# A change to a kernel

A Trainium2 kernel in Tile. Each change is traced through the code before it is run; then its result is given, and at the end why.

## The inputs

From the reference program:

~~~python
D_MODEL = 1024
BATCH = 1
SEQ = 2048
DEPTH = 1
MIX_WIDTH = D_MODEL
ATTN_HEAD_DIM = 64
ATTN_WIDTH = MIX_WIDTH // 2
ATTN_HEADS = ATTN_WIDTH // ATTN_HEAD_DIM
ATTN_KV_HEADS = ATTN_HEADS // 4
ATTN_KV_WIDTH = ATTN_KV_HEADS * ATTN_HEAD_DIM
WINDOW = 128
ATTN_BLOCK = 128
HGRN_KEY_DIM = 128
HGRN_WIDTH = MIX_WIDTH - ATTN_WIDTH
HGRN_HEADS = HGRN_WIDTH // HGRN_KEY_DIM
HGRN_VAL_DIM = HGRN_WIDTH // HGRN_HEADS
HGRN_KEY_WIDTH = HGRN_HEADS * HGRN_KEY_DIM
CHUNK = 64
IN_SPLITS = (ATTN_WIDTH, ATTN_KV_WIDTH, ATTN_KV_WIDTH, HGRN_KEY_WIDTH, HGRN_KEY_WIDTH, HGRN_WIDTH, HGRN_WIDTH)
IN_COLS = sum(IN_SPLITS)
IN_OFFSETS = tuple(int(s) for s in np.cumsum(IN_SPLITS)[:-1])
D_FF = ((8 * D_MODEL) // 3 + 255) // 256 * 256
CONV_WIDTH = 3
N_MOD = 6
EPS = 1e-6
kernel_name = "hymba_style_swa_sink_hgrn2_convffn_adaln"
_drawn_inputs = setup_inputs
def setup_inputs(seed: int = 0) -> dict:
    key = jax.random.key(seed)
    ks = jax.random.split(key, 18)
    f32 = jnp.float32
    def normal(k, shape, scale):
        return jax.random.normal(k, shape, f32) * scale
    def gain(k, shape):
        return 1.0 + 0.05 * jax.random.normal(k, shape, f32)
    return {
        "x": normal(ks[0], (BATCH, SEQ, D_MODEL), 1.0),
        "c": normal(ks[1], (BATCH, D_MODEL), 1.0),
        "ada_w": normal(ks[2], (DEPTH, D_MODEL, N_MOD * D_MODEL), 0.5 * D_MODEL ** -0.5),
        "ada_b": normal(ks[3], (DEPTH, N_MOD * D_MODEL), 0.02),
        "mix_norm_g": gain(ks[4], (DEPTH, D_MODEL)),
        "w_in": normal(ks[5], (DEPTH, D_MODEL, IN_COLS), D_MODEL ** -0.5),
        "b_in": normal(ks[6], (DEPTH, IN_COLS), 0.02),
        "attn_sinks": normal(ks[7], (DEPTH, ATTN_HEADS), 0.5),
        "attn_out_g": gain(ks[8], (DEPTH, ATTN_WIDTH)),
        "hgrn_lb_logits": normal(ks[9], (DEPTH + 1, HGRN_KEY_WIDTH), 0.5),
        "hgrn_out_g": gain(ks[10], (DEPTH, HGRN_WIDTH)),
        "w_out": normal(ks[11], (DEPTH, MIX_WIDTH, D_MODEL), MIX_WIDTH ** -0.5),
        "ffn_norm_g": gain(ks[12], (DEPTH, D_MODEL)),
        "w_up": normal(ks[13], (DEPTH, D_MODEL, 2 * D_FF), D_MODEL ** -0.5),
        "conv_w": normal(ks[14], (DEPTH, CONV_WIDTH, D_FF), CONV_WIDTH ** -0.5),
        "conv_b": normal(ks[15], (DEPTH, D_FF), 0.02),
        "w_down": normal(ks[16], (DEPTH, D_FF, D_MODEL), D_FF ** -0.5),
        "final_norm_g": gain(ks[17], (D_MODEL,)),
    }
def setup_inputs(seed=0):
    import zlib
    import numpy as np
    out = dict(_drawn_inputs(seed))
    spreads = {}
    factors = {'mix_norm_g': 4.266,
     'b_in': 4.078,
     'attn_sinks': 200.0,
     'attn_out_g': 25.741,
     'hgrn_lb_logits': 8.0,
     'hgrn_out_g': 7.74,
     'ffn_norm_g': 4.108,
     'conv_b': 26.143}
    for name, (base, spread) in spreads.items():
        noise = np.random.default_rng([zlib.crc32(name.encode()), seed]).standard_normal(out[name].shape)
        drawn = base * np.exp(spread * noise) if base else spread * noise
        out[name] = __import__('jax').numpy.asarray(drawn.astype(out[name].dtype))
    for name, factor in factors.items():
        out[name] = (out[name] * factor).astype(out[name].dtype)
    return out
~~~

## The kernel

This version passes the check below. Parts that the changes do not touch are left out, as marked.

~~~python
from contextlib import ExitStack
import concourse.bass as bass
import concourse.tile as tile
from concourse import mybir
from concourse.masks import make_identity
from concourse._compat import with_exitstack
F32 = mybir.dt.float32
F32R = mybir.dt.float32r
I32 = mybir.dt.int32
U32 = mybir.dt.uint32
AF = mybir.ActivationFunctionType
ALU = mybir.AluOpType
# ... lines 13 to 15 left out
P = 128
D = 1024
KT = D // P
T = 2048
NB = T // P
EPS = 1e-6
GT = 512
NG = T // GT
BPG = GT // P
HT = 1024
FF = 2816
NFF = FF // P
NEG = -1.0e30
@with_exitstack
def kernel_body(ctx, tc, x, c, ada_w, ada_b, mix_norm_g, w_in, b_in, attn_sinks, attn_out_g,
                             hgrn_lb_logits, hgrn_out_g, w_out, ffn_norm_g, w_up, conv_w, conv_b, w_down,
                             final_norm_g, out):
    nc = tc.nc
    V, S, G, TE, SY = nc.vector, nc.scalar, nc.gpsimd, nc.tensor, nc.sync
    x_v, out_v = x[0], out[0]
    ada_v = ada_w[0].rearrange("(k p) n -> p k n", p=P)
    win_v = w_in[0].rearrange("(k p) n -> p k n", p=P)
    wout_v = w_out[0].rearrange("(k p) n -> p k n", p=P)
    wup_v = w_up[0].rearrange("(k p) n -> p k n", p=P)
    wdn_v = w_down[0]
# ... lines 41 to 47 stand in the diff
        return psp.tile([P, 512], F32, tag=tag, bufs=BANKS[tag], name=name)
    turn = [0]
# ... lines 50 to 56 stand in the diff
    def w_raw(shape, nm):
        return wp.tile(shape, F32, tag="wraw", name=f"{nm}r")
    ident = const.tile([P, P], F32, name="ident")
    make_identity(nc, ident)
    ones = const.tile([P, 2], F32, name="ones")
    V.memset(ones, 1.0)
    mhalf = const.tile([P, 8], F32, name="mhalf")
    V.memset(mhalf, -0.5)
    cols = const.tile([P, 208], F32, name="cols")
    names = {}
    def load_rows(eng, dst, specs, base):
        r = 0
        for nm, src, n, view in specs:
            d = dst[r:r + n, :]
            if view is not None:
                d = d.rearrange("r (g e) -> r g e", g=2)
            eng.dma_start(out=d, in_=src)
# ... lines 74 to 78 left out
    def col(nm, i=0, n=1):
        o = names[nm] + i
        return cols[:, o:o + n]
    modc = const.tile([P, 48], F32, name="modc")
    abm = const.tile([P, 4, KT], F32, name="abm")
    def mod_piece(raw, t, ps, eng):
        if eng is TE:
            n, rhs = KT, cond
        else:
            eng.tensor_tensor(out=raw, in0=raw, in1=cond.unsqueeze(2).broadcast_to([P, KT, P]), op=ALU.mult)
            for n in (4, 2):
                eng.tensor_tensor(out=raw[:, 0:n, :], in0=raw[:, 0:n, :], in1=raw[:, n:2 * n, :], op=ALU.add)
            rhs = ones
        for k in range(n):
            TE.matmul(ps[:, 0:1], lhsT=raw[:, k, :], rhs=rhs[:, k:k + 1], start=k == 0, stop=k == n - 1)
        V.tensor_tensor(out=modc[:, t:t + 1], in0=ps[:, 0:1], in1=col("ada_b", t), op=ALU.add)
    def mod_ab(slot, gname, shift0, scale0, k0, n):
        ks_ = slice(k0, k0 + n)
        V.scalar_tensor_tensor(out=abm[:, slot, ks_], in0=modc[:, scale0 + k0:scale0 + k0 + n], scalar=1.0,
                               in1=col(gname, k0, n), op0=ALU.add, op1=ALU.mult)
        V.tensor_copy(out=abm[:, slot + 1, ks_], in_=modc[:, shift0 + k0:shift0 + k0 + n])
    def rstd_of(pool, ss, n, width, nm):
        v = pool.tile([P, n], F32, tag="rs_v", bufs=4, name=f"rv_{nm}")
        G.tensor_scalar(out=v, in0=ss, scalar1=1.0 / width, scalar2=EPS, op0=ALU.mult, op1=ALU.add)
        r = pool.tile([P, n], F32, tag="rs_r", bufs=4, name=f"rr_{nm}")
        G.tensor_tensor(out=r, in0=v, in1=mhalf[:, 0:n], op=ALU.pow)
        return r
    def split(src, hi, lo, hi_eng=None, lo_eng=None):
        if hi_eng is V:
            V.tensor_copy(out=hi, in_=src)
        else:
            S.activation(hi, src, AF.Copy)
        (lo_eng or V).tensor_tensor(out=lo, in0=src, in1=hi.bitcast(F32), op=ALU.subtract)
    def norm_rows(pool, xt, nm, tag, bufs):
        ss = pool.tile([P, 2], F32, tag="ss", bufs=4, name=f"ss_{nm}")
        for i in range(2):
            junk = pool.tile([P, 512], F32, tag=tag, bufs=bufs, name=f"junk_{nm}_{i}")
            S.activation(junk, xt[:, i * 512:(i + 1) * 512], AF.Square, accum_out=ss[:, i:i + 1])
        V.tensor_tensor(out=ss[:, 0:1], in0=ss[:, 0:1], in1=ss[:, 1:2], op=ALU.add)
        return rstd_of(pool, ss[:, 0:1], 1, D, nm)
    def modulate_k(pool, xn, slot, k, hhi, hlo, nm, tag, bufs, ps, hi_eng=None):
        for b in range(BPG):
            TE.transpose(ps[:, b * P:(b + 1) * P], xn[b][:, k * P:(k + 1) * P], ident)
        hf = pool.tile([P, GT], F32, tag=tag, bufs=bufs, name=f"hf_{nm}_{k}")
        S.activation(hf, ps, AF.Identity, scale=abm[:, slot, k:k + 1], bias=abm[:, slot + 1, k:k + 1])
        split(hf, hhi[:, k, :], hlo[:, k, :], hi_eng)
    def mm3(ps, lh, ll, rh, rl, first, last):
        TE.matmul(ps, lhsT=lh, rhs=rh, start=first, stop=False)
# ... lines 127 to 132 stand in the diff
        su = setup.enter_context(tc.tile_pool(name="su", bufs=1))
        rA = su.tile([P, P], F32, name="rA")
        rc = su.tile([KT, P], F32, name="rc")
        SY.dma_start(out=rc, in_=rows_of(c[0]))
        nA = load_rows(S, rA, [
            ("ada_b", rows_of(ada_b[0]), 48, None),
            ("mix_g", rows_of(mix_norm_g[0]), 8, None),
            ("b_in", rows_of(b_in[0]), 22, None),
        ], 0)
        psC = bank("rowsC", "tp")
        TE.transpose(psC[:, 0:KT], rc, ident[0:KT, 0:KT])
        cond = const.tile([P, KT], F32, name="cond")
        S.activation(cond, psC[:, 0:KT], AF.Sigmoid)
        V.tensor_tensor(out=cond, in0=psC[:, 0:KT], in1=cond, op=ALU.mult)
        xs = []
        ada0 = {}
        def load_x(b):
            t = mt.tile([P, D], F32, tag="x", bufs=4, name=f"x_{b}")
            SY.dma_start(out=t, in_=x_v[b * P:(b + 1) * P, :])
            return t
        def load_ada0(t):
            ada0[t] = su.tile([P, KT, P], F32, tag="ada0", bufs=8, name=f"ada0_{t}")
            SY.dma_start(out=ada0[t], in_=ada_v[:, :, t * P:(t + 1) * P])
        xs += [load_x(b) for b in range(BPG)]
        load_ada0(KT)
        load_ada0(0)
        psA = bank("rowsA", "tp")
        TE.transpose(psA[:, 0:nA], rA[0:nA, :], ident[0:nA, 0:nA])
        V.tensor_copy(out=cols[:, 0:nA], in_=psA[:, 0:nA])
        def norm_x(t, b):
            r = norm_rows(mt, t, f"x{b}", "ln", 3)
            if b < BPG:
                S.activation(t, t, AF.Copy, scale=r)
            else:
                V.tensor_scalar(out=t, in0=t, scalar1=r, scalar2=None, op0=ALU.mult)
        def new_h(nm):
            return (hp_.tile([P, KT, GT], F32R, tag="hhi", name=f"hhi_{nm}"),
                    hp_.tile([P, KT, GT], F32R, tag="hlo", name=f"hlo_{nm}"))
# ... lines 171 to 176 left out
        def load_wi(pp, nm):
            c0 = 1792 + pp * 256
            ws = []
# ... lines 180 to 186 left out
        def load_wq(pp, nm):
            ws = [w_tiles([P, KT, P], f"{nm}_{jj}") for jj in range(2)]
            for q in range(2):
# ... lines 190 to 194 left out
                for jj in range(2):
                    wh, wl = (t[:, kq, :].rearrange("p k (g e) -> p k g e", g=2) for t in ws[jj])
                    split(r[:, :, :, jj * 64:(jj + 1) * 64], wh, wl)
            return ws
        units = []
        for g in range(NG):
            def add(key, fn, a):
                units.append(((g,) + key, fn, a, f"w{g}_" + "_".join(str(e) for e in key)))
# ... lines 203 to 273 left out
        V.tensor_copy(out=cols[:, nA:nA + nB], in_=psB[:, 0:nB])
        lbt = su.tile([P, 4, 4], F32, name="lbt")
        V.tensor_tensor(out=lbt[:, 0, :], in0=col("lb", 0, 4), in1=col("lb", 4, 4), op=ALU.max)
        V.tensor_tensor(out=lbt[:, 1, :], in0=col("lb", 0, 4), in1=lbt[:, 0, :], op=ALU.subtract)
        V.tensor_tensor(out=lbt[:, 2, :], in0=col("lb", 4, 4), in1=lbt[:, 0, :], op=ALU.subtract)
        S.activation(lbt[:, 1:3, :], lbt[:, 1:3, :], AF.Exp)
        V.tensor_tensor(out=lbt[:, 2, :], in0=lbt[:, 1, :], in1=lbt[:, 2, :], op=ALU.add)
        V.reciprocal(out=lbt[:, 2, :], in_=lbt[:, 2, :])
        lbc = m1.tile([P, 4], F32, name="lbc")
        V.tensor_tensor(out=lbc, in0=lbt[:, 1, :], in1=lbt[:, 2, :], op=ALU.mult)
        omc = m1.tile([P, 4], F32, name="omc")
        V.tensor_scalar(out=omc, in0=lbc, scalar1=-1.0, scalar2=1.0, op0=ALU.mult, op1=ALU.add)
        sink = m1.tile([P, 8], F32, name="sink")
        SY.dma_start(out=sink, in_=attn_sinks[0].partition_broadcast(P))
        nsink = m1.tile([P, 8], F32, name="nsink")
        V.tensor_scalar(out=nsink, in0=sink, scalar1=-1.0, scalar2=None, op0=ALU.mult)
        bi_bc = m1.tile([P, 512], F32, name="bi_bc")
        SY.dma_start(out=bi_bc, in_=b_in[0, 1792:2304].partition_broadcast(P))
        ip = su.tile([P, P], I32, name="ip")
        G.iota(ip, pattern=[[0, P]], base=0, channel_multiplier=1)
        it = su.tile([P, P], I32, name="it")
        G.iota(it, pattern=[[1, P]], base=0, channel_multiplier=0)
        ix = su.tile([P, P], I32, name="ix")
        V.tensor_tensor(out=ix, in0=ip, in1=it, op=ALU.bitwise_xor)
        fx = su.tile([P, P], F32, name="fx")
        V.tensor_copy(out=fx, in_=ix)
        fp = su.tile([P, P], F32, name="fp")
        V.tensor_copy(out=fp, in_=ip)
        ft = su.tile([P, P], F32, name="ft")
        V.tensor_copy(out=ft, in_=it)
        mc_q = m1.tile([P, P], U32, name="mc_q")
        V.tensor_tensor(out=mc_q, in0=ft, in1=fp, op=ALU.is_le)
        mc_s = m1.tile([P, P], F32, name="mc_s")
        V.tensor_tensor(out=mc_s, in0=fp, in1=ft, op=ALU.is_le)
        mp_s = m1.tile([P, P], F32, name="mp_s")
        V.tensor_tensor(out=mp_s, in0=fp, in1=ft, op=ALU.is_gt)
        up_s = su.tile([P, P], F32, name="up_s")
        V.tensor_tensor(out=up_s, in0=ft, in1=fp, op=ALU.is_gt)
        lev = {}
        for h in (1, 2, 4, 8, 16):
            t1 = su.tile([P, P], F32, name=f"lvt{h}")
            V.scalar_tensor_tensor(out=t1, in0=fx, scalar=float(h), in1=up_s, op0=ALU.is_ge, op1=ALU.mult)
            lev[h] = m1.tile([P, P], U32, name=f"lev{h}")
            V.scalar_tensor_tensor(out=lev[h], in0=fx, scalar=float(2 * h), in1=t1, op0=ALU.is_lt, op1=ALU.mult)
        def bc4(m):
            return m.unsqueeze(1).broadcast_to([P, 4, P])
        setup.close()
        mt2 = mx.enter_context(tc.tile_pool(name="mt2", bufs=2, reuse_waits="tile"))
# ... lines 322 to 324 left out
        def mod_end():
            for k in range(KT):
                mod_ab(2, "ffn_g", 24, 32, k, 1)
            gp = bank("gates_t", "tp")
            TE.transpose(gp[0:8, 0:P], modc[:, 16:24], ident)
            TE.transpose(gp[0:8, P:2 * P], modc[:, 40:48], ident)
            grow = m1.tile([8, 2, P], F32, name="grow")
            V.tensor_copy(out=grow, in_=gp[0:8, 0:2 * P].rearrange("p (a b) -> p a b", a=2))
# ... lines 333 to 339 stand in the diff
                    t = defer.pop(0)
                    raw = mt2.tile([P, KT, P], F32, tag="ada", bufs=1, name=f"ada_{t}")
                    SY.dma_start(out=raw, in_=ada_v[:, :, t * P:(t + 1) * P])
                    mod_piece(raw, t, bank(f"mod_ps{t}", "tp"), V)
                    if not defer:
                        mod_end()
            def proj(w, name):
                ps = bank(name, "mm")
                for k in range(KT):
                    mm3(ps, w[0][:, k, :], w[1][:, k, :], hhi[:, k, :], hlo[:, k, :], k == 0, k == KT - 1)
                return ps
            def proj_i():
                i_tok = mt.tile([P, BPG, 512], F32, tag="i_tok", bufs=1, name=f"itok_{g}")
                for pp in range(2):
                    ws = weights(g, "i", pp)
                    for bp in range(2):
                        ps = bank(f"ps_i{g}_{pp}_{bp}", "mm").rearrange("p (a b) -> p a b", a=2)
                        for bb in range(2):
                            b = 2 * bp + bb
                            bs = slice(b * P, (b + 1) * P)
                            for k in range(KT):
                                wh, wl = (t[:, k % 4, :] for t in ws[k // 4])
                                mm3(ps[:, bb, :], hhi[:, k, bs], hlo[:, k, bs], wh, wl, k == 0, k == KT - 1)
                        cs = slice(pp * 256, (pp + 1) * 256)
                        V.tensor_tensor(out=i_tok[:, 2 * bp:2 * bp + 2, cs], in0=ps,
                                        in1=bi_bc[:, cs].unsqueeze(1).broadcast_to([P, 2, 256]), op=ALU.add)
                return i_tok
            def proj_attn():
                ps = proj(weights(g, "k", 0), f"ps_k{g}")
                kT = mt2.tile([P, GT], F32, tag="kT", name=f"kT_{g}")
                S.activation(kT, ps, AF.Identity, bias=col("b_in", 4))
                ps = proj(weights(g, "v", 0), f"ps_v{g}")
                vT = mt.tile([P, GT], F32, tag="vT", bufs=1, name=f"vT_{g}")
                S.activation(vT, ps, AF.Identity, bias=col("b_in", 5))
                ps = bank(f"vtp_{g}", "tp")
                for b in range(BPG):
# ... lines 376 to 379 left out
                for pp in range(2):
                    ws = weights(g, "qp", pp)
# ... lines 382 to 388 left out
            def attention(qT, kT, v_tok):
                st_, cm, osbs = {}, {}, {}
                def scores(u):
                    b, kvg = divmod(u, 2)
                    gb = g * BPG + b
                    bs = slice(b * P, (b + 1) * P)
                    hp = slice(kvg * 64, kvg * 64 + 64)
# ... lines 396 to 411 left out
                    st = mt2.tile([P, 5, 4], F32, tag="st", bufs=4, name=f"st_{nm}")
# ... lines 413 to 424 left out
                def values(u):
                    b, kvg = divmod(u, 2)
                    gb = g * BPG + b
                    hp = slice(kvg * 64, kvg * 64 + 64)
                    hs = slice(kvg * 4, kvg * 4 + 4)
                    nm = f"{gb}_{kvg}"
                    pst = bank(f"pT_{nm}", "at")
                    for j in range(4):
                        TE.transpose(pst[:, j * P:(j + 1) * P], cm[u][:, j, :], ident)
                    pst = pst.rearrange("p (a b) -> p a b", a=4)
                    pc = mt2.tile([P, 4, P], F32, tag="pc", name=f"pc_{nm}")
                    V.tensor_tensor(out=pc, in0=pst, in1=bc4(mc_s), op=ALU.mult)
                    if gb > 0:
                        pp_ = mt2.tile([P, 4, P], F32, tag="pp", name=f"pp_{nm}")
                        V.tensor_tensor(out=pp_, in0=pst, in1=bc4(mp_s), op=ALU.mult)
                        vp = vk_prev[0] if b == 0 else v_tok[:, b - 1, :]
                    ops = bank(f"att_o{nm}", "at")[:, 0:256].rearrange("p (h e) -> p h e", e=64)
                    for j in range(4):
                        TE.matmul(ops[:, j, :], lhsT=pc[:, j, :], rhs=v_tok[:, b, hp], start=True, stop=gb == 0)
                        if gb > 0:
                            TE.matmul(ops[:, j, :], lhsT=pp_[:, j, :], rhs=vp[:, hp], start=False, stop=True)
                    if kvg == 0:
                        osbs[b] = mt2.tile([P, 8, 64], F32, tag="osb", name=f"osb_{gb}")
                    V.tensor_tensor(out=osbs[b][:, hs, :], in0=ops,
                                    in1=st_[u][:, 4, :].unsqueeze(2).broadcast_to([P, 4, 64]), op=ALU.mult)
                def finish(b):
                    gb = g * BPG + b
                    osf = osbs[b].rearrange("p h e -> p (h e)")
                    sqa = mt2.tile([P, 512], F32, tag="sqa", bufs=1, name=f"sqa_{gb}")
                    ss = mt2.tile([P, 1], F32, tag="ss", bufs=4, name=f"ssa_{gb}")
                    S.activation(sqa, osf, AF.Square, accum_out=ss)
                    r = rstd_of(mt2, ss, 1, 512, f"a{gb}")
                    V.tensor_scalar(out=osf, in0=osf, scalar1=r, scalar2=None, op0=ALU.mult)
                    pst = bank(f"att_t{gb}", "at")
                    for k in range(4):
                        TE.transpose(pst[:, k * P:(k + 1) * P], osf[:, k * P:(k + 1) * P], ident)
# ... lines 461 to 468 stand in the diff
                    if u + 1 < n:
                        scores(u + 1)
                    values(u)
                    if u % 2 == 0 and u > 0:
                        finish(u // 2 - 1)
                finish(BPG - 1)
                vk_prev[:] = [v_tok[:, BPG - 1, :], kT[:, GT - P:GT]]
            qs, ks, fs, ats, on, kts, tots = {}, {}, {}, {}, {}, {}, {}
            def gate_mul(pool, ps, bcol, tag, bufs, nm):
                a = pool.tile([P, GT], F32, tag=tag, bufs=bufs, name=f"a_{nm}")
                S.activation(a, ps, AF.Identity, bias=bcol)
                sg = mt.tile([P, GT], F32, tag="sg", bufs=2, name=f"s_{nm}")
                S.activation(sg, ps, AF.Sigmoid, bias=bcol)
                G.tensor_tensor(out=a, in0=a, in1=sg, op=ALU.mult)
                return a
            def hg_q(h, ps):
                qs[h] = gate_mul(mt, ps, col("b_in", 6 + h), "q", 4, f"q{g}_{h}")
            def hg_f(h, ps):
                f = mt.tile([P, GT], F32, tag="f", name=f"f_{g}_{h}")
                S.activation(f, ps, AF.Sigmoid, bias=col("b_in", 10 + h))
                V.tensor_scalar(out=f, in0=f, scalar1=omc[:, h:h + 1], scalar2=lbc[:, h:h + 1], op0=ALU.mult,
                                op1=ALU.add)
                k = mt.tile([P, GT], F32, tag="K", bufs=2, name=f"K_{g}_{h}")
                V.tensor_scalar(out=k, in0=f, scalar1=-1.0, scalar2=1.0, op0=ALU.mult, op1=ALU.add)
                fs[h], ks[h] = f, k
            def hg_scores(hs_):
# ... lines 495 to 497 left out
                def full(h, label):
                    ps = bank(f"lv_{g}_{h}_{label}", "hg")
                    for cc in range(4):
                        cs = slice(cc * P, (cc + 1) * P)
                        TE.matmul(ps[:, cs], lhsT=ks[h][:, cs], rhs=qs[h][:, cs], start=True, stop=True)
# ... lines 503 to 507 left out
                while w <= 64:
                    ns = GT // (2 * w)
                    for h in hs_:
                        q, k, at = qs[h], ks[h], ats[h]
# ... lines 512 to 538 left out
                for h in hs_:
                    pst = bank(f"ktp_{g}_{h}", "hg")
                    for cc in range(4):
                        cs = slice(cc * P, (cc + 1) * P)
                        TE.transpose(pst[:, cs], ks[h][:, cs], ident)
                    kts[h] = mt.tile([P, 4, P], F32, tag="KT", name=f"KT_{g}_{h}")
                    S.activation(kts[h], pst.rearrange("p (a b) -> p a b", a=4), AF.Copy)
            def hg_state(hs_):
                st_in = {}
                for h in hs_:
                    nm = f"{g}_{h}"
                    hc = slice(h * P, (h + 1) * P)
                    ups = bank(f"U_{nm}", "hg").rearrange("p (a b) -> p a b", a=4)
                    for cc in range(4):
                        TE.matmul(ups[:, cc, :], lhsT=kts[h][:, cc, :], rhs=i_tok[:, cc, hc], start=True, stop=True)
# ... lines 554 to 556 left out
                    for cc in range(4):
                        dst = car if cc == 3 else mid[:, cc, :]
                        if st_in[h][cc] is None:
                            V.tensor_copy(out=dst, in_=ups[:, cc, :])
                        else:
                            V.scalar_tensor_tensor(out=dst, in0=st_in[h][cc], scalar=tots[h][:, cc:cc + 1],
                                                   in1=ups[:, cc, :], op0=ALU.mult, op1=ALU.add)
                    scar[h] = car
                for h in hs_:
                    nm = f"{g}_{h}"
                    hc = slice(h * P, (h + 1) * P)
                    ops = bank(f"ho_{nm}", "hg").rearrange("p (a b) -> p a b", a=4)
                    for cc in range(4):
                        cs = slice(cc * P, (cc + 1) * P)
                        s_in = st_in[h][cc]
                        TE.matmul(ops[:, cc, :], lhsT=ats[h][:, cc, :], rhs=i_tok[:, cc, hc], start=True,
                                  stop=s_in is None)
                        if s_in is not None:
                            TE.matmul(ops[:, cc, :], lhsT=qs[h][:, cs], rhs=s_in, start=False, stop=True)
                    on[h] = mt2.tile([P, 4, P], F32, tag="on", bufs=4, name=f"on_{nm}")
                    S.activation(on[h], ops, AF.Square)
                    ss = mt.tile([P, 4], F32, tag="ss4", bufs=4, name=f"ssh_{nm}")
                    V.tensor_reduce(out=ss, in_=on[h], axis=AX.X, op=ALU.add)
                    r = rstd_of(mt, ss, 4, P, f"h{nm}")
                    V.tensor_tensor(out=on[h], in0=ops, in1=r.unsqueeze(2).broadcast_to([P, 4, P]), op=ALU.mult)
            def hg_out(h, ps):
                nm = f"{g}_{h}"
                gt = gate_mul(mt2, ps, col("b_in", 18 + h), "gt", 2, f"g{nm}")
                pst = bank(f"otp_{nm}", "tp")
# ... lines 586 to 592 stand in the diff
                hg_q(0, ps0[0])
                hg_q(1, ps0[1])
                hg_f(0, ps0[2])
                hg_f(1, ps0[3])
            else:
                for h in range(2):
                    proj_h(hg_q, h, "hq")
                    proj_h(hg_f, h, "hf")
            if g + 1 < NG:
                xs = [load_x((g + 1) * BPG + b) for b in range(BPG)]
                for b in range(BPG):
                    norm_x(xs[b], (g + 1) * BPG + b)
            weights(g, "i", 0, ahead=1)
# ... lines 606 to 608 left out
            for h in range(2, 4):
                proj_h(hg_q, h, "hq")
                after()
                proj_h(hg_f, h, "hf")
# ... lines 613 to 619 left out
            weights(g, "hg", 0)
            attention(*qkv)
            for h in range(4):
                proj_h(hg_out, h, "hg")
                after()
            if g + 1 < NG:
                hh = new_h(f"{g + 1}")
# ... lines 627 to 795 stand in the diff
def kernel(**inputs):
    import numpy as _np
    import concourse.bacc as _bacc
    import concourse.tile as _tile
    from concourse import mybir as _mybir
    from concourse.bass_utils import run_bass_kernel_spmd as _run
    nc = _bacc.Bacc("TRN2", target_bir_lowering=False, num_devices=1)
    arrays, args = {}, []
    for name in _INS:
        a = _np.ascontiguousarray(inputs[name])
        arrays[f"in_{name}_dram"] = a
        args.append(nc.dram_tensor(f"in_{name}_dram", a.shape, _mybir.dt.from_np(a.dtype), kind="ExternalInput").ap())
    for i, (shape, dtype) in enumerate(_OUTS):
        dt = _mybir.dt.from_np(_np.dtype(dtype))
        args.append(nc.dram_tensor(f"out_{i}_dram", shape, dt, kind="ExternalOutput").ap())
# ... lines 811 to 813 left out
    got = tuple(r.results[0][f"out_{i}_dram"] for i in range(len(_OUTS)))
    return got[0]
~~~

## The check

Each version is built for the chip and then run in the instruction-level simulator with its race detector on. The run must end, and the outputs must be finite and agree with the reference within bounds. A version can fail by a data race, a semaphore race, a deadlock, NaN or inf, wrong values, a read of memory that it has not written, or a refusal by the build. The simulator fills memory that was never written with NaN and refuses most reads of bytes that still belong to an earlier tile. Tile gives a tile its slot at its first write; tiles of one tag take their slots in the order in which the code first writes them, while other ready work may be reordered; a deadlock over slots is found when the kernel is built.

## Change 1, to the kernel above

~~~diff
--- before.py
+++ after.py
@@ -41,7 +41,10 @@
     const = ctx.enter_context(tc.tile_pool(name="const", bufs=1))
     dram = ctx.enter_context(tc.tile_pool(name="dram", bufs=1, space=DRAM))
     psp = ctx.enter_context(tc.tile_pool(name="psp", bufs=1, space=PSUM))
-    mix_d = [dram.tile([D, HT], F32, name=f"mix_d{i}") for i in range(T // HT)]
+    mix_d = [dram.tile([P, BPG, KT, P], F32, name=f"mix_d{i}") for i in range(NG)]
+    x1_d = [dram.tile([P, D], F32, name=f"x1_d{i}") for i in range(NB)]
+    h2_d = [dram.tile([P, KT, HT], F32, name=f"h2_d{i}") for i in range(T // HT)]
+    act_d = [[dram.tile([P, HT], F32, name=f"act_d{i}_{ff}") for ff in range(NFF)] for i in range(T // HT)]
     mod_d = dram.tile([16, P], F32, name="mod_d")
     BANKS = {"mm": 3, "hg": 2, "at": 2, "tp": 1}
     def bank(name, tag):
@@ -50,7 +53,6 @@
     def spare(name, tags=("hg", "hg", "at", "at")):
         turn[0] += 1
         return bank(name, tags[turn[0] % len(tags)])
-    hp_ = ctx.enter_context(tc.tile_pool(name="hp", bufs=1))
     wp = ctx.enter_context(tc.tile_pool(name="wp", bufs=3))
     def w_tiles(shape, nm):
         return (wp.tile(shape, F32R, tag="whi", name=f"{nm}h"), wp.tile(shape, F32R, tag="wlo", name=f"{nm}l"))
@@ -127,6 +129,7 @@
         TE.matmul(ps, lhsT=lh, rhs=rl, start=False, stop=False)
         TE.matmul(ps, lhsT=ll, rhs=rh, start=False, stop=last)
     with ExitStack() as mx:
+        hp_ = mx.enter_context(tc.tile_pool(name="hp", bufs=1))
         mt = mx.enter_context(tc.tile_pool(name="mt", bufs=2))
         m1 = mx.enter_context(tc.tile_pool(name="m1", bufs=1))
         setup = ExitStack()
@@ -333,7 +336,6 @@
             for i in range(2):
                 SY.dma_start(out=mod_d[8 * i:8 * i + 8, :], in_=grow[:, i, :])
         for g in range(NG):
-            lb0 = (g % 2) * GT
             hhi, hlo = hh
             def after():
                 if defer:
@@ -461,8 +463,7 @@
                     mo = mt2.tile([P, 4, P], F32, tag="mo", name=f"mo_{gb}")
                     V.tensor_tensor(out=mo, in0=pst.rearrange("p (a b) -> p a b", a=4),
                                     in1=col("ag", 0, 4).unsqueeze(2).broadcast_to([P, 4, P]), op=ALU.mult)
-                    SY.dma_start(out=mix_d[g // 2][0:512, lb0 + b * P:lb0 + (b + 1) * P]
-                                 .rearrange("(k p) t -> p k t", p=P), in_=mo)
+                    SY.dma_start(out=mix_d[g][:, b, 0:4, :], in_=mo)
                 n = 2 * BPG
                 scores(0)
                 for u in range(n):
@@ -586,7 +587,7 @@
                 for cc in range(4):
                     TE.transpose(pst[:, cc * P:(cc + 1) * P], on[h][:, cc, :], ident)
                 V.scalar_tensor_tensor(out=gt, in0=pst, scalar=col("hg", h), in1=gt, op0=ALU.mult, op1=ALU.mult)
-                SY.dma_start(out=mix_d[g // 2][512 + h * P:512 + (h + 1) * P, lb0:lb0 + GT], in_=gt)
+                SY.dma_start(out=mix_d[g][:, :, 4 + h, :], in_=gt.rearrange("p (b t) -> p b t", b=BPG))
             def proj_h(fn, h, nm):
                 fn(h, proj(weights(g, nm, h), f"ps_{nm}{g}_{h}"))
             if g == 0:
@@ -627,169 +628,280 @@
                 for k in range(KT):
                     modulate_k(mt, xs, 0, k, hh[0], hh[1], f"h{g + 1}", "ln", 3, bank(f"tp{g + 1}_{k}", "tp"), V)
         assert not defer
-    f1 = ctx.enter_context(tc.tile_pool(name="f1", bufs=1, reuse_waits="tile"))
-    ft_ = ctx.enter_context(tc.tile_pool(name="ft", bufs=2, reuse_waits="tile"))
+    ta = ctx.enter_context(tc.tile_pool(name="ta", bufs=1, reuse_waits="tile"))
+    tb = ctx.enter_context(tc.tile_pool(name="tb", bufs=1, reuse_waits="tile"))
+    sp = ctx.enter_context(tc.tile_pool(name="sp", bufs=1, reuse_waits="tile"))
+    gp_ = ctx.enter_context(tc.tile_pool(name="gp", bufs=1, reuse_waits="tile"))
+    wk = ctx.enter_context(tc.tile_pool(name="wk", bufs=1, reuse_waits="tile"))
     mod_f = mod_d.rearrange("r e -> (r e)")
-    gate_f = None
-    def chunk_tiles(ch, nm):
-        pool, sfx = (hp_, "") if ch == 0 else (f1, "2")
-        return (pool.tile([P, KT, GT], F32R, tag="hhi" + sfx, name=f"{nm}h"),
-                pool.tile([P, KT, GT], F32R, tag="hlo" + sfx, name=f"{nm}l"))
-    def load_wout(hf_, pc_):
-        cs = slice(pc_ * 256, (pc_ + 1) * 256)
-        ws = []
+    KH = KT // 2
+    ring = ("mm", "hg", "at", "mm", "hg", "at", "mm")
+    def acc(name):
+        turn[0] += 1
+        return bank(name, ring[turn[0] % len(ring)])
+    def w4(name, dt=F32, n=D):
+        return wk.tile([P, n], dt, tag="w4", bufs=6, name=name)
+    def w2(name):
+        return wk.tile([P, GT], F32, tag="w2", bufs=2, name=name)
+    def t_block(i, nm):
+        pool = ta if i < 3 else tb
+        return (pool.tile([P, KH, GT], F32R, tag=f"T{i}h", name=f"{nm}h"),
+                pool.tile([P, KH, GT], F32R, tag=f"T{i}l", name=f"{nm}l"))
+    def s_tile(nm):
+        return sp.tile([P, 2, KH * P], F32, tag="s", name=nm)
+    def flat(t):
+        return t.rearrange("p k t -> p (k t)")
+    def load_gate(i):
+        t = gp_.tile([P, D], F32, tag="gate", name=f"gate{i}")
+        SY.dma_start(out=t, in_=mod_f[i * D:(i + 1) * D].partition_broadcast(P))
+        return t
+    def load_wout(nh, kh):
+        w = t_block(3 + 2 * nh + kh, f"wo{nh}{kh}")
         for q in range(2):
-            nm = f"wo{hf_}_{pc_}_{q}"
-            r = w_raw([P, 4, 256], nm)
-            SY.dma_start(out=r, in_=wout_v[:, 4 * q:4 * q + 4, cs])
-            G.tensor_tensor(out=r, in0=r, in1=gate_m[:, cs].unsqueeze(1).broadcast_to([P, 4, 256]), op=ALU.mult)
-            w = w_tiles([P, 4, 256], nm)
-            split(r, w[0], w[1])
-            ws.append(w)
-        return ws
-    def load_mix(hf_, ch):
-        t = chunk_tiles(ch, f"m{hf_}_{ch}")
-        for k in range(0, KT, 2):
-            m = w_raw([P, 2, GT], f"mr_{hf_}_{ch}_{k}")
-            SY.dma_start(out=m, in_=mix_d[hf_][k * P:(k + 2) * P, ch * GT:(ch + 1) * GT]
-                         .rearrange("(a p) t -> p a t", p=P))
-            split(m, t[0][:, k:k + 2, :], t[1][:, k:k + 2, :], lo_eng=G if k % 4 else V)
-        return t
-    def load_up(hf_, ff):
-        ws = []
+            k0 = kh * KH + 2 * q
+            r = w_raw([P, 2, 512], f"wor{nh}{kh}{q}")
+            SY.dma_start(out=r, in_=wout_v[:, k0:k0 + 2, nh * 512:(nh + 1) * 512])
+            split(r, w[0][:, 2 * q:2 * q + 2, :], w[1][:, 2 * q:2 * q + 2, :], lo_eng=G if q else V)
+        return w
+    def load_mix(b):
+        r = w_raw([P, KT, P], f"mr{b}")
+        SY.dma_start(out=r, in_=mix_d[b // BPG][:, b % BPG, :, :])
+        a = w_tiles([P, KT, P], f"m{b}")
+        split(r, a[0], a[1])
+        xt = w4(f"x1_{b}")
+        SY.dma_start(out=xt, in_=x_v[b * P:(b + 1) * P, :])
+        return a, xt
+    def norm_block(b, xt):
+        r = norm_rows(wk, xt, f"f{b}", "w2", 2)
+        xn = w4(f"xn{b}")
+        V.tensor_scalar(out=xn, in0=xt, scalar1=r, scalar2=None, op0=ALU.mult)
+        hf = w4(f"hf{b}")
+        for i in range(2):
+            ps = bank(f"tpg{b}_{i}", "tp")
+            for kk in range(KH):
+                k = i * KH + kk
+                TE.transpose(ps[:, kk * P:(kk + 1) * P], xn[:, k * P:(k + 1) * P], ident)
+            for kk in range(KH):
+                k = i * KH + kk
+                S.activation(hf[:, k * P:(k + 1) * P], ps[:, kk * P:(kk + 1) * P], AF.Identity,
+                             scale=abm[:, 2, k:k + 1], bias=abm[:, 3, k:k + 1])
+        t0 = (b % 8) * P
+        SY.dma_start(out=h2_d[b // 8][:, :, t0:t0 + P], in_=hf.rearrange("p (k t) -> p k t", k=KT))
+    T_OF = {"B11": 0, "B21": 1, "T2": 2, "T3": 3, "T1": 4, "T4": 5, "B22": 6}
+    tops = {}
+    def new_t(hf_, keys):
+        for key in keys:
+            tops[key] = t_block(T_OF[key], f"t{hf_}_{key}")
+    def build_t(hf_, k, early, late, eng=G, lo_eng=V):
+        rl = w_raw([P, 2, GT], f"tl{hf_}_{k}")
+        SY.dma_start(out=rl, in_=h2_d[hf_][:, k, :].rearrange("p (c t) -> p c t", c=2))
+        rh = w_raw([P, 2, GT], f"th{hf_}_{k}")
+        SY.dma_start(out=rh, in_=h2_d[hf_][:, KH + k, :].rearrange("p (c t) -> p c t", c=2))
+        tt = s_tile(f"tt{hf_}_{k}")
+        def put(key, src):
+            split(src, tops[key][0][:, k, :], tops[key][1][:, k, :], lo_eng=lo_eng)
+        eng.tensor_tensor(out=tt[:, 0, :], in0=rl[:, 1, :], in1=rl[:, 0, :], op=ALU.subtract)
+        eng.tensor_tensor(out=tt[:, 1, :], in0=rh[:, 1, :], in1=tt[:, 0, :], op=ALU.subtract)
+        if early:
+            put("B11", rl[:, 0, :])
+            put("B21", rh[:, 0, :])
+            put("T2", tt[:, 1, :])
+        if late:
+            eng.tensor_tensor(out=rl[:, 1, :], in0=rh[:, 1, :], in1=rl[:, 1, :], op=ALU.subtract)
+            put("T3", rl[:, 1, :])
+            put("T1", tt[:, 0, :])
+            eng.tensor_tensor(out=tt[:, 1, :], in0=rh[:, 0, :], in1=tt[:, 1, :], op=ALU.subtract)
+            put("T4", tt[:, 1, :])
+            put("B22", rh[:, 1, :])
+    halo = gp_.tile([P, NFF, 2], F32, name="halo")
+    V.memset(halo, 0.0)
+    def prep_up(hf_, ff):
+        nm = f"{hf_}_{ff}"
+        raw = []
         for which in range(2):
-            nm = f"wu{hf_}_{ff}_{which}"
-            r = w_raw([P, KT, P], nm)
+            r = w_raw([P, KT, P], f"wu{nm}_{which}")
             c0 = which * FF + ff * P
             SY.dma_start(out=r, in_=wup_v[:, :, c0:c0 + P])
-            w = w_tiles([P, KT, P], nm)
-            split(r, w[0], w[1])
-            ws.append(w)
-        return ws
-    def prefetch(hf_):
-        wo = load_wout(hf_, 0)
-        return [load_mix(hf_, 0), load_mix(hf_, 1)], wo
-    gate_m = f1.tile([P, D], F32, name="gate_m")
-    SY.dma_start(out=gate_m, in_=mod_f[0:D].partition_broadcast(P))
-    ahead = prefetch(0)
+            raw.append(r)
+        ru, rv = (flat(r).rearrange("p (a n) -> p a n", a=2) for r in raw)
+        wu = w_tiles([P, KT, P], f"wus{nm}")
+        split(raw[0], wu[0], wu[1])
+        st = s_tile(f"s{nm}")
+        G.tensor_tensor(out=st[:, 0, :], in0=rv[:, 0, :], in1=rv[:, 1, :], op=ALU.add)
+        G.tensor_tensor(out=rv[:, 0, :], in0=ru[:, 0, :], in1=rv[:, 0, :], op=ALU.subtract)
+        G.tensor_tensor(out=st[:, 1, :], in0=st[:, 0, :], in1=ru[:, 0, :], op=ALU.subtract)
+        wv = w_tiles([P, KT, P], f"wvs{nm}")
+        split(raw[1], wv[0], wv[1])
+        ws = (sp.tile([P, KT, P], F32R, tag="sh", name=f"ws{nm}h"), sp.tile([P, KT, P], F32R, tag="sl", name=f"ws{nm}l"))
+        split(st, flat(ws[0]).rearrange("p (a n) -> p a n", a=2), flat(ws[1]).rearrange("p (a n) -> p a n", a=2))
+        G.tensor_tensor(out=st[:, 1, :], in0=ru[:, 1, :], in1=st[:, 1, :], op=ALU.subtract)
+        w4_ = (sp.tile([P, KH, P], F32R, tag="s4h", name=f"w4{nm}h"), sp.tile([P, KH, P], F32R, tag="s4l", name=f"w4{nm}l"))
+        split(st[:, 1, :], flat(w4_[0]), flat(w4_[1]))
+        def part(w, i):
+            return tuple(t[:, i * KH:(i + 1) * KH, :] for t in w)
+        return {"A11": part(wu, 0), "A12": part(wu, 1), "S3": part(wv, 0), "A22": part(wv, 1), "S1": part(ws, 0),
+                "S2": part(ws, 1), "S4": w4_}
+    PRODUCTS = {1: ("A11", "B11", "X"), 2: ("A12", "B21", "X"), 3: ("S4", "B22", "W"), 4: ("A22", "T4", "Z"),
+                5: ("S1", "T1", "W"), 6: ("S2", "T2", "Y"), 7: ("S3", "T3", "Z")}
+    def up(hf_, ff, ws, order, between):
+        nm = f"{hf_}_{ff}"
+        ps = {}
+        ub = w4(f"ub{nm}", n=2 + HT)
+        vv = w4(f"v{nm}").rearrange("p (c t) -> p c t", c=2)
+        u2 = w2(f"u2{nm}")
+        uc = ub[:, 2:2 + HT].rearrange("p (c t) -> p c t", c=2)
+        V.tensor_copy(out=ub[:, 0:2], in_=halo[:, ff, :])
+        done = set()
+        for n, pr in enumerate(order):
+            wk_, tk, bk = PRODUCTS[pr]
+            if bk not in ps:
+                ps[bk] = acc(f"ps_u{nm}{bk}")
+                first = True
+            else:
+                first = False
+            (wh, wl), (th, tl) = ws[wk_], tops[tk]
+            for k in range(KH):
+                mm3(ps[bk], wh[:, k, :], wl[:, k, :], th[:, k, :], tl[:, k, :], first and k == 0, k == KH - 1)
+            done.add(pr)
+            if pr == 1:
+                S.activation(u2, ps["X"], AF.Copy)
+            if pr == 6:
+                V.tensor_tensor(out=u2, in0=ps["Y"], in1=u2, op=ALU.add)
+            if {6, 7} <= done and pr in (6, 7):
+                V.tensor_tensor(out=vv[:, 1, :], in0=ps["Z"], in1=u2, op=ALU.add)
+            if pr == 2:
+                S.activation(uc[:, 0, :], ps["X"], AF.Copy)
+            if pr == 5:
+                V.tensor_tensor(out=vv[:, 1, :], in0=ps["W"], in1=vv[:, 1, :], op=ALU.add)
+            if pr == 4:
+                V.tensor_tensor(out=vv[:, 0, :], in0=ps["Z"], in1=u2, op=ALU.add)
+            if pr == 3:
+                V.tensor_tensor(out=uc[:, 1, :], in0=ps["W"], in1=u2, op=ALU.add)
+            if n in between:
+                between[n]()
+        V.tensor_copy(out=halo[:, ff, :], in_=ub[:, HT:HT + 2])
+        cc = w4(f"cc{nm}")
+        S.activation(cc, ub[:, 2:2 + HT], AF.Identity, scale=col("cw", 2 * NFF + ff), bias=col("cb", ff))
+        V.scalar_tensor_tensor(out=cc, in0=ub[:, 1:1 + HT], scalar=col("cw", NFF + ff), in1=cc, op0=ALU.mult,
+                               op1=ALU.add)
+        V.scalar_tensor_tensor(out=cc, in0=ub[:, 0:HT], scalar=col("cw", ff), in1=cc, op0=ALU.mult, op1=ALU.add)
+        S.activation(cc, cc, AF.Silu)
+        V.tensor_tensor(out=cc, in0=cc, in1=vv.rearrange("p c t -> p (c t)"), op=ALU.mult)
+        SY.dma_start(out=act_d[hf_][ff], in_=cc)
+    def prep_down(hf_, ch, ff, acts):
+        nm = f"{hf_}_{ch}_{ff}"
+        r = w_raw([P, D], f"wd{nm}")
+        SY.dma_start(out=r, in_=wdn_v[ff * P:(ff + 1) * P, :])
+        w = w_tiles([P, D], f"wds{nm}")
+        if ff % 2 == 0:
+            ra = w4(f"ar{nm}").rearrange("p (i t) -> p i t", i=2)
+            for i in range(2):
+                SY.dma_start(out=ra[:, i, :], in_=act_d[hf_][ff + i][:, ch * GT:(ch + 1) * GT])
+            ah = w4(f"ah{nm}", F32R).rearrange("p (i t) -> p i t", i=2)
+            al = w4(f"al{nm}", F32R).rearrange("p (i t) -> p i t", i=2)
+            split(ra, ah, al)
+            acts[:] = [ah, al]
+        split(r, w[0], w[1])
+        return w, (acts[0][:, ff % 2, :], acts[1][:, ff % 2, :])
+    def down_mm(ps, unit, b4, first, last):
+        (wh, wl), (ah, al) = unit
+        bs = slice(b4 * P, (b4 + 1) * P)
+        for nh in range(2):
+            ns = slice(nh * 512, (nh + 1) * 512)
+            mm3(ps[b4][nh], ah[:, bs], al[:, bs], wh[:, ns], wl[:, ns], first, last)
+    def finish(hf_, b, ps, x2):
+        for nh in range(2):
+            ns = slice(nh * 512, (nh + 1) * 512)
+            t = w2(f"t{b}_{nh}")
+            V.tensor_tensor(out=t, in0=ps[nh], in1=gate[:, ns], op=ALU.mult)
+            V.tensor_tensor(out=x2[:, ns], in0=t, in1=x2[:, ns], op=ALU.add)
+        r = norm_rows(wk, x2, f"o{b}", "w2", 2)
+        V.scalar_tensor_tensor(out=x2, in0=x2, scalar=r, in1=fin_g, op0=ALU.mult, op1=ALU.mult)
+        SY.dma_start(out=out_v[b * P:(b + 1) * P, :], in_=x2)
+    def load_x2(b):
+        t = sp.tile([P, D], F32, tag=("sh", "sl")[b % 2], name=f"x2_{b}")
+        SY.dma_start(out=t, in_=x1_d[b])
+        return t
+    mixes = [load_mix(0)]
+    gate = load_gate(0)
+    wo = [[load_wout(nh, kh) for kh in range(2)] for nh in range(2)]
+    mixes.append(load_mix(1))
+    fin_g = gp_.tile([P, D], F32, name="fin_g")
+    SY.dma_start(out=fin_g, in_=final_norm_g.partition_broadcast(P))
+    pend = None
+    for b in range(NB):
+        if b + 2 < NB:
+            mixes.append(load_mix(b + 2))
+        (ah, al), xt = mixes[b]
+        for nh in range(2):
+            ps = acc(f"ps_o{b}_{nh}")
+            for k in range(KT):
+                wh, wl = (t[:, k % KH, :] for t in wo[nh][k // KH])
+                mm3(ps, ah[:, k, :], al[:, k, :], wh, wl, k == 0, k == KT - 1)
+            ns = slice(nh * 512, (nh + 1) * 512)
+            t = w2(f"ot{b}_{nh}")
+            V.tensor_tensor(out=t, in0=ps, in1=gate[:, ns], op=ALU.mult)
+            G.tensor_tensor(out=xt[:, ns], in0=t, in1=xt[:, ns], op=ALU.add)
+        SY.dma_start(out=x1_d[b], in_=xt)
+        if pend is not None:
+            norm_block(*pend)
+        pend = (b, xt)
+        if b == 9:
+            new_t(0, ("B11", "B21", "T2"))
+        if 10 <= b < 14:
+            build_t(0, b - 10, True, False)
+    norm_block(*pend)
+    new_t(0, ("T3", "T1", "T4", "B22"))
+    ups = prep_up(0, 0)
+    for k in range(KH):
+        build_t(0, k, False, True)
+    gate = load_gate(1)
+    order0 = (1, 6, 2, 7, 5, 4, 3)
+    order1 = (1, 7, 2, 6, 5, 4, 3)
     for hf_ in range(T // HT):
-        t0 = hf_ * HT
-        x1 = []
-        def load_x1():
-            b = len(x1)
-            t = f1.tile([P, D], F32, tag="x1", bufs=8, name=f"x1_{hf_}_{b}")
-            SY.dma_start(out=t, in_=x_v[t0 + b * P:t0 + (b + 1) * P, :])
-            x1.append(t)
-        def norm_mod(ch):
-            hi, lo = chunk_tiles(ch, f"h2_{hf_}_{ch}")
-            xns = []
-            for b in range(4 * ch, 4 * ch + 4):
-                r = norm_rows(f1, x1[b], f"f{hf_}_{b}", "cc", 3)
-                xn = ft_.tile([P, D], F32, tag="draw", bufs=4, name=f"xn_{hf_}_{b}")
-                V.tensor_scalar(out=xn, in0=x1[b], scalar1=r, scalar2=None, op0=ALU.mult)
-                xns.append(xn)
-            for k in range(KT):
-                modulate_k(f1, xns, 2, k, hi, lo, f"g{hf_}_{ch}", "cc", 3, spare(f"tpg{hf_}_{ch}_{k}"), V)
-            return hi, lo
-        mx_, wo = ahead
-        for b in range(8):
-            load_x1()
-        h2 = []
-        for pc_ in range(4):
-            cs = slice(pc_ * 256, (pc_ + 1) * 256)
-            ws = wo
-            for bp in range(4):
-                ps = bank(f"ps_o{hf_}_{pc_}_{bp}", "mm").rearrange("p (a b) -> p a b", a=2)
-                for bb in range(2):
-                    b = 2 * bp + bb
-                    bs = slice((b % 4) * P, (b % 4 + 1) * P)
-                    ah, al = mx_[b // 4]
-                    for k in range(KT):
-                        wh, wl = (t[:, k % 4, :] for t in ws[k // 4])
-                        mm3(ps[:, bb, :], ah[:, k, bs], al[:, k, bs], wh, wl, k == 0, k == KT - 1)
-                for bb in range(2):
-                    b = 2 * bp + bb
-                    V.tensor_tensor(out=x1[b][:, cs], in0=ps[:, bb, :], in1=x1[b][:, cs], op=ALU.add)
-                if bp == 0 and pc_ < 3:
-                    wo = load_wout(hf_, pc_ + 1)
-                if pc_ == 3 and bp == 0:
-                    wu = load_up(hf_, 0)
-                if pc_ == 3 and bp % 2 == 1:
-                    h2.append(norm_mod(bp // 2))
-        if gate_f is None:
-            gate_f = f1.tile([P, D], F32, name="gate_f")
-            SY.dma_start(out=gate_f, in_=mod_f[D:2 * D].partition_broadcast(P))
-            halo = f1.tile([P, NFF, 2], F32, name="halo")
-            V.memset(halo, 0.0)
-        acts = {}
-        def up(ff):
-            acts[ff] = []
-            ws = wu if ff == 0 else load_up(hf_, ff)
-            for ch in range(2):
-                nm = f"{hf_}_{ff}_{ch}"
-                pss = []
-                for which in range(2):
-                    ps = bank(f"ps_uv{nm}_{which}", "mm")
-                    wh, wl = ws[which]
-                    for k in range(KT):
-                        mm3(ps, wh[:, k, :], wl[:, k, :], h2[ch][0][:, k, :], h2[ch][1][:, k, :], k == 0, k == KT - 1)
-                    pss.append(ps)
-                pu, pv = pss
-                ub = ft_.tile([P, 2 + GT], F32, tag="ub", name=f"ub_{nm}")
-                V.tensor_copy(out=ub[:, 0:2], in_=halo[:, ff, :])
-                S.activation(ub[:, 2:2 + GT], pu, AF.Copy)
-                V.tensor_copy(out=halo[:, ff, :], in_=ub[:, GT:GT + 2])
-                cc = f1.tile([P, GT], F32, tag="cc", bufs=3, name=f"cc_{nm}")
-                S.activation(cc, pu, AF.Identity, scale=col("cw", 2 * NFF + ff), bias=col("cb", ff))
-                V.scalar_tensor_tensor(out=cc, in0=ub[:, 1:1 + GT], scalar=col("cw", NFF + ff), in1=cc,
-                                       op0=ALU.mult, op1=ALU.add)
-                V.scalar_tensor_tensor(out=cc, in0=ub[:, 0:GT], scalar=col("cw", ff), in1=cc,
-                                       op0=ALU.mult, op1=ALU.add)
-                S.activation(cc, cc, AF.Silu)
-                V.tensor_tensor(out=cc, in0=cc, in1=pv, op=ALU.mult)
-                ah = ft_.tile([P, GT], F32R, tag="ah", bufs=5, name=f"ah_{nm}")
-                al = ft_.tile([P, GT], F32R, tag="al", bufs=5, name=f"al_{nm}")
-                split(cc, ah, al)
-                acts[ff].append((ah, al))
-        def down(p):
-            ws = {}
-            for i in range(2):
-                ff = 2 * p + i
-                nm = f"{hf_}_{ff}"
-                r = ft_.tile([P, D], F32, tag="draw", bufs=4, name=f"wd_{nm}")
-                SY.dma_start(out=r, in_=wdn_v[ff * P:(ff + 1) * P, :])
-                G.tensor_tensor(out=r, in0=r, in1=gate_f, op=ALU.mult)
-                for nh in range(2):
-                    dh = ft_.tile([P, 512], F32R, tag="dh", bufs=4, name=f"dh_{nm}_{nh}")
-                    dl = ft_.tile([P, 512], F32R, tag="dl", bufs=4, name=f"dl_{nm}_{nh}")
-                    split(r[:, nh * 512:(nh + 1) * 512], dh, dl)
-                    ws[i, nh] = (dh, dl)
-            for ch in range(2):
-                for b4 in range(4):
-                    b = 4 * ch + b4
-                    bs = slice(b4 * P, (b4 + 1) * P)
-                    for nh in range(2):
-                        ps = spare(f"ps_d{hf_}_{p}_{nh}_{b}")
-                        for i in range(2):
-                            ah, al = acts[2 * p + i][ch]
-                            dh, dl = ws[i, nh]
-                            mm3(ps, ah[:, bs], al[:, bs], dh, dl, i == 0, i == 1)
-                        ns = slice(nh * 512, (nh + 1) * 512)
-                        V.tensor_tensor(out=x1[b][:, ns], in0=ps, in1=x1[b][:, ns], op=ALU.add)
-        for p in range(NFF // 2):
-            up(2 * p)
-            if p > 0:
-                down(p - 1)
-            up(2 * p + 1)
-        if hf_ + 1 < T // HT:
-            ahead = prefetch(hf_ + 1)
-        down(NFF // 2 - 1)
-        fin_g = ft_.tile([P, D], F32, tag="draw", bufs=4, name=f"fin_g{hf_}")
-        SY.dma_start(out=fin_g, in_=final_norm_g.partition_broadcast(P))
-        for b in range(8):
-            r = norm_rows(f1, x1[b], f"o{hf_}_{b}", "cc", 3)
-            V.scalar_tensor_tensor(out=x1[b], in0=x1[b], scalar=r, in1=fin_g, op0=ALU.mult, op1=ALU.mult)
-            SY.dma_start(out=out_v[t0 + b * P:t0 + (b + 1) * P, :], in_=x1[b])
+        for ff in range(NFF):
+            cur = ups
+            if ff + 1 < NFF:
+                ups = prep_up(hf_, ff + 1)
+            else:
+                acts = []
+                units = [prep_down(hf_, 0, f, acts) for f in range(2)]
+            up(hf_, ff, cur, order0 if ff == 0 and hf_ == 0 else order1, {})
+        todo = [(ch, ff) for ch in range(2) for ff in range(NFF)]
+        nxt = 2
+        for ch in range(2):
+            ps = []
+            for b4 in range(BPG):
+                ps.append([acc(f"ps_d{hf_}{ch}{b4}{nh}") if b4 * 2 + nh < 7 else bank(f"ps_d{hf_}{ch}{b4}{nh}", "tp")
+                           for nh in range(2)])
+            tail = 2
+            for ff in range(NFF):
+                if ff < NFF - tail:
+                    for b4 in range(BPG):
+                        down_mm(ps, units[ff], b4, ff == 0, False)
+                if nxt < len(todo):
+                    c_, f_ = todo[nxt]
+                    if f_ == 0:
+                        acts, units_n = [], []
+                    u = prep_down(hf_, c_, f_, acts)
+                    (units if c_ == ch else units_n).append(u)
+                    nxt += 1
+                elif hf_ == 0 and ff == NFF - 1:
+                    ups = prep_up(1, 0)
+                if hf_ == 0 and ch == 1 and ff in (2, 6, 10, 14):
+                    if ff == 2:
+                        new_t(1, tuple(T_OF))
+                    build_t(1, (ff - 2) // 4, True, True)
+            b0 = hf_ * 8 + ch * BPG
+            x2s = [load_x2(b0), load_x2(b0 + 1)]
+            for b4 in range(BPG):
+                for ff in range(NFF - tail, NFF):
+                    down_mm(ps, units[ff], b4, False, ff == NFF - 1)
+                finish(hf_, b0 + b4, ps[b4], x2s[b4])
+                if b4 + 2 < BPG:
+                    x2s.append(load_x2(b0 + b4 + 2))
+            if ch == 0:
+                units = units_n
 _INS = ['x', 'c', 'ada_w', 'ada_b', 'mix_norm_g', 'w_in', 'b_in', 'attn_sinks', 'attn_out_g', 'hgrn_lb_logits',
         'hgrn_out_g', 'w_out', 'ffn_norm_g', 'w_up', 'conv_w', 'conv_b', 'w_down', 'final_norm_g']
 _OUTS = [((1, T, D), 'float32')]
~~~

### Trace

1. The diff, in order:
- `mix_d` becomes four [P, BPG, KT, P] DRAM tiles. `x1_d`, `h2_d` and `act_d` are new DRAM tiles.
- Pool `hp` moves into the `mx` stack, and `lb0` goes away.
- The two mix stores take the new layout.
- The tail is rewritten. It has pools `ta`/`tb` (tags T0..T6, h and l), `sp` (tags s, sh, sl, s4h, s4l, bufs=1), `gp` and `wk` (w4 bufs 6, w2 bufs 2). PSUM banks come from `acc` over a 7-entry ring plus "tp".
- Up is a seven-product scheme (X, Y, Z, W). Down accumulates into eight banks, and `load_x2` borrows sh/sl.

2. Mix layout. Attention writes `mix_d[g][:, b, 0:4, :]` for every b. `hg_out` writes `[:, :, 4 + h, :]` for h 0..3, with `gt` viewed as (b t). Together k = 0..7 is covered for all b before `load_mix` reads `[:, b % BPG, :, :]`. Attention's row k*128+p goes to [p, k], which is the order `wout_v` uses. This closes.

3. Space in the tail, bytes per partition:
- T blocks: 14 × 8192 = 114688.
- `sp`: 3 × 4096 + 2 × 2048 = 16384.
- `gp`: 4096 + 4096 + 176, about 8384 padded.
- `wk`: six of 4104, about 24768 padded, plus 4096, giving 28864.
- `wp`: 9 × 4096 = 36864.
- `const`: about 1760.

The sum is about 206944, against about 208 KiB, the usable size the Trainium skill's SBUF page gives. It fits, since `mx` has closed with `hp` in it.

4. Are the products right? `st[0]` = A21 + A22 = S1 and `rv[0]` = A11 − A21 = S3. `st[1]` = S1 − A11 = S2, and later A12 − S2 = S4, written after `ws` was split from it. T1 = B12 − B11, T2 = B22 − T1 and T3 = B22 − B12. T4 is stored as B21 − T2, the negated form, and is added.
- X = P1 gives u2, then X = P1 + P2 = C11.
- u2 + P6 gives U2. `vv[1]` = P7 + U2, then + P5 = C22.
- `vv[0]` = Z (P7 + P4) + U2 = C21, and `uc[1]` = W (P5 + P3) + U2 = C12.

The algebra closes.

5. Does adding P2 onto X after `stop` lose the sum? The second product carries `start` False and nothing else opens a group in that bank. The Trainium skill's PSUM page says the last flag has no observable effect and the bits stay set until the next first matmul, so on the chip it accumulates. The read by `S.activation(u2, ps["X"], AF.Copy)` and the following write are an ordinary tracked dependence on one tile.

6. Output-projection loop slots, w4 with six buffers. At a middle trip b = 5, x1_4 (pend), x1_5, x1_6 and x1_7 are live, then xn4 and hf4: six. The next x1 waits for releases that do not depend on it. At b = 9 `new_t` takes T0..T2, while `wo` holds T3..T6. The late T blocks come after the loop's last product. This closes.

7. Up pipeline: `prep_up(hf_, ff + 1)` stands before `up(hf_, ff)`, while `sh` and `sl` have one buffer. ws(ff+1) waits for P5 and P6 of ff. Those need T blocks, ws(ff), and slots in w4, w2 and PSUM. `prep_up` takes none of w4, w2 or PSUM, so the products of ff are ready work that can go ahead. No slot cycle exists here.

8. Down, PSUM. Seven `acc` turns cover mm 3, hg 2 and at 2, and the eighth tile is "tp": all eight banks are held until `finish` reads them. The tail matmuls of ff 20 and 21 write banks already held, so they need nothing from `finish` beyond what has been placed.

9. Down, counting `nxt`. `todo` has 44 entries and nxt starts at 2. In ch 0 there are 22 trips, giving 24. In ch 1, ff 0..19 bring it to 44. ff 20 meets neither branch. At ff 21, with hf_ 0, `elif hf_ == 0 and ff == NFF - 1` runs `ups = prep_up(1, 0)`. Its `wu`/`wv` want two whi slots while units 20 and 21 hold two of three. wu takes the third and wv waits for a unit whose reads are the tail matmuls, which step 8 leaves free to run. That closes.

10. The same call first-writes `ws1_0h` and `ws1_0l`, tags sh and sl, bufs=1. Past their own split, their only readers are products 6 and 5 of `up(1, 0)`, in the next trip of `hf_`. Right after the ff loop stands `x2s = [load_x2(b0), load_x2(b0 + 1)]` with b0 = 4. `tag=("sh", "sl")[b % 2]` gives x2_4 the slot sh and x2_5 the slot sl. Can x2_4 be placed before ws1_0? Its first write is later in the code, so by tag order it comes second and must wait until ws1_0h is released.

11. Can `up(1, 0)` run to release it? `order1` opens X, Z, Y and W in turn; S1's product 5 needs the fourth bank, W. All eight banks belong to ch 1's `ps_d`. `finish` frees a bank only by `V.tensor_tensor(out=t, in0=ps[nh], in1=gate[:, ns], op=ALU.mult)` with t in w2, two buffers. t4_0 and t4_1 take both. They are released only after `V.tensor_tensor(out=x2[:, ns], in0=t, in1=x2[:, ns], op=ALU.add)`, which needs the loaded x2_4. So at most two banks come free, and the next w2 tile, the norm's junk, also waits.

12. The cycle: x2_4 waits for slot sh; sh waits for products 5 and 6 of `up(1, 0)`; product 5 waits for a fourth bank; the banks wait for w2; w2 waits for x2_4. No reordering of ready work breaks it, since the tag order is fixed. For ch 0 of the same half the slots were free: the last ws of that half had been read by `up(0, 21)`, and no `prep_up` stood before `load_x2`.

13. Remaining places. The halo is memset before its first read. `act_d`, `h2_d` and `x1_d` are each written before being read under the same names. `gate` for the down step is loaded after the projection's reads. No other fault shows in these places.

14. Weighing: the algebra, layouts and space hold, and the slot cycle over sh/sl at the end of the first half is met on every schedule. The forecast is a deadlock found while building.

Verdict before the run: it deadlocks (chance of passing: 4 in 100).

### Result

The version deadlocked.

~~~text
DeadlockException: Deadlock detected!
Tile x2_4_14668 (needed by I-14669, InstDMACopy from kernel.py::823) is waiting for a slot of tag 'sh' of pool 'sp' (bufs=1); all of that tag's slots are held by ws1_0h_14659.
Tile x2_5_14670 (needed by I-14671, InstDMACopy from kernel.py::823) is waiting for a slot of tag 'sl' of pool 'sp' (bufs=1); all of that tag's slots are held by ws1_0l_14660.
Tile wvs1_1h_14808 (needed by I-14810, InstActivation from kernel.py::112) is waiting for a slot of tag 'whi' of pool 'wp' (bufs=3); all of that tag's slots are held by wus1_0h_14647, wus1_1h_14800, wvs1_0h_14655.
Tile wu1_2_1r_14930 (needed by I-14931, InstDMACopy from kernel.py::724) is waiting for a slot of tag 'wraw' of pool 'wp' (bufs=3); all of that tag's slots are held by wu1_1_0r_14796, wu1_1_1r_14798, wu1_2_0r_14928.
Tile ps_u1_0Y_14865 (needed by I-14866, InstMatmult from kernel.py::128) is waiting for a slot of tag 'hg' of pool 'psp' (bufs=2); all of that tag's slots are held by ps_d0110_13861, ps_d0130_13865.
Tile ps_u1_0W_14880 (needed by I-14881, InstMatmult from kernel.py::128) is waiting for a slot of tag 'at' of pool 'psp' (bufs=2); all of that tag's slots are held by ps_d0111_13862, ps_u1_0X_14825.
Tile ps_u1_1X_14957 (needed by I-14958, InstMatmult from kernel.py::128) is waiting for a slot of tag 'mm' of pool 'psp' (bufs=3); all of that tag's slots are held by ps_d0120_13863, ps_d0121_13864, ps_u1_0Z_14839.
If the tiles on a line above must be live at the same time, raise bufs= for their tag or give some of them another tag.
  line 923, in kernel: with _tile.TileContext(nc) as tc:
~~~

## Why change 1 failed

Another version passed the same check. Against the failing version (the hunks that bear on the fault; 2 others are left out):

~~~diff
--- before.py
+++ after.py
@@ -716,6 +716,8 @@
     halo = gp_.tile([P, NFF, 2], F32, name="halo")
     V.memset(halo, 0.0)
     def prep_up(hf_, ff):
+        return prep_up_sums(*prep_up_raw(hf_, ff))
+    def prep_up_raw(hf_, ff):
         nm = f"{hf_}_{ff}"
         raw = []
         for which in range(2):
@@ -732,6 +734,8 @@
         G.tensor_tensor(out=st[:, 1, :], in0=st[:, 0, :], in1=ru[:, 0, :], op=ALU.subtract)
         wv = w_tiles([P, KT, P], f"wvs{nm}")
         split(raw[1], wv[0], wv[1])
+        return nm, ru, st, wu, wv
+    def prep_up_sums(nm, ru, st, wu, wv):
         ws = (sp.tile([P, KT, P], F32R, tag="sh", name=f"ws{nm}h"), sp.tile([P, KT, P], F32R, tag="sl", name=f"ws{nm}l"))
         split(st, flat(ws[0]).rearrange("p (a n) -> p a n", a=2), flat(ws[1]).rearrange("p (a n) -> p a n", a=2))
         G.tensor_tensor(out=st[:, 1, :], in0=ru[:, 1, :], in1=st[:, 1, :], op=ALU.subtract)
@@ -887,7 +887,7 @@
                     (units if c_ == ch else units_n).append(u)
                     nxt += 1
                 elif hf_ == 0 and ff == NFF - 1:
-                    ups = prep_up(1, 0)
+                    ups = prep_up_raw(1, 0)
                 if hf_ == 0 and ch == 1 and ff in (2, 6, 10, 14):
                     if ff == 2:
                         new_t(1, tuple(T_OF))
@@ -902,6 +902,8 @@
                     x2s.append(load_x2(b0 + b4 + 2))
             if ch == 0:
                 units = units_n
+            elif hf_ == 0:
+                ups = prep_up_sums(*ups)
 _INS = ['x', 'c', 'ada_w', 'ada_b', 'mix_norm_g', 'w_in', 'b_in', 'attn_sinks', 'attn_out_g', 'hgrn_lb_logits',
         'hgrn_out_g', 'w_out', 'ffn_norm_g', 'w_up', 'conv_w', 'conv_b', 'w_down', 'final_norm_g']
 _OUTS = [((1, T, D), 'float32')]
~~~

The first two waits that the message lists give it: `x2_4` waits for tag `sh`, held by `ws1_0h`, and `x2_5` for `sl`, held by `ws1_0l`; each tag has bufs=1.

At ch 1, ff 21 of the first half, `ups = prep_up(1, 0)` first-writes the `ws` pair. `x2s = [load_x2(b0), load_x2(b0 + 1)]` comes later in the code and asks for the same tags, so by tag order it comes second.

Past its own split, the `ws` pair is read only by products 5 and 6 of `up(1, 0)`. Those need banks W and Y. Eight `ps_d` tiles hold all PSUM; `finish` frees a bank only through a `w2` tile (two buffers), and both `t` tiles wait for `x2`. So two banks come free, which `ps_u1_0X` and `ps_u1_0Z` take. `ps_u1_0Y` then waits on `ps_d0110` and `ps_d0130`. The cycle closes.

The rule is Tile's slot order, stated in the check. The repair splits the call: `ups = prep_up_raw(1, 0)` stays, and `ups = prep_up_sums(*ups)` runs after ch 1's `finish` calls, so every `x2` tile precedes `ws`. That cures the cycle. The two hunks left out are not printed, and the argument does not rest on them.

On a chip. The build stops while the instructions are being ordered, so no program exists and nothing reaches a chip.

The trace in hindsight. The forecast was right. Steps 10 to 12 decided it: the sh/sl slots, the w2 limit that lets two banks go, and the missing third and fourth banks. The message bears out the slots and the banks: X and Z placed, Y and W waiting, `x2_4` and `x2_5` blocked. It prints no line for `w2`, so that link rests on the code. Step 3 is incomplete; steps 10 to 12 hold in what they decide. Step 9's doubt over `whi` is settled as far as the printed holders `wus1_0h` and `wvs1_0h` show both were placed. The terms that step 3 lists do sum to 206944, but its `wk` line leaves out the tags `ss`, `rs_v` and `rs_r`, which `norm_rows` and `rstd_of` take from `wk` with four buffers each: 12 tiles of 32 padded bytes, 384 in all. The sum is then 207328, which still fits in about 208 KiB. Steps 4 and 5, on the products and on accumulating after `stop`, were not run, as the build stopped first; the passing version's `up` is not printed, so the run shown does not settle step 5.

To carry over. When a new tile borrows a bufs=1 tag from a prefetched tile, compare the order of first writes in the code, then follow the earlier tile's readers through PSUM and scratch slots back to the later tile's user.
